# A change to a kernel

A Trainium2 kernel in Tile. Each change is traced through the code before it is run; then its result is given, and at the end why.

## The inputs

From the reference program:

~~~python
D_MODEL = 1024
BATCH = 1
SEQ = 1024
DEPTH = 1
DEC_BATCH = 1
DEC_SEQ = 256
PAST_LEN = 128
D_PLE = 256
D_CONV = D_MODEL // 2
D_RWKV = D_MODEL // 2
HEAD_SIZE = 64
N_HEADS = D_RWKV // HEAD_SIZE
LORA_W = 64
LORA_A = 64
LORA_G = 128
D_FF = 11 * D_MODEL // 4
NORM_EPS = 1e-6
GN_EPS = HEAD_SIZE * 1e-5
IN_SIZES = (D_CONV, D_CONV, D_CONV, D_RWKV, D_RWKV, D_RWKV,
            LORA_W + LORA_A, LORA_W + LORA_A, LORA_G, D_MODEL, D_MODEL)
IN_COLS = sum(IN_SIZES)
kernel_name = 'hybrid_bidir_conv_rwkv7_encoder'
_drawn_inputs = setup_inputs
def setup_inputs(seed: int = 0) -> dict:
    key = jax.random.key(seed)
    ks = iter(jax.random.split(key, 48))
    L = DEPTH
    def nrm(shape, scale):
        return scale * jax.random.normal(next(ks), shape, jnp.float32)
    def gain(shape):
        return 1.0 + nrm(shape, 0.05)
    return {
        'x_prompt': nrm((BATCH, SEQ, D_MODEL), 1.0),
        'x_sample': nrm((DEC_BATCH, DEC_SEQ, D_MODEL), 1.0),
        'p_prompt': nrm((DEPTH, BATCH, SEQ, D_PLE), 1.0),
        'p_sample': nrm((DEPTH, DEC_BATCH, DEC_SEQ, D_PLE), 1.0),
        'norm_mix_pre': gain((L, D_MODEL)),
        'norm_mix_post': gain((L, D_MODEL)),
        'norm_ffn_pre': gain((L, D_MODEL)),
        'norm_ffn_post': gain((L, D_MODEL)),
        'norm_ple_post': gain((L, D_MODEL)),
        'w_in': nrm((L, D_MODEL, IN_COLS), D_MODEL ** -0.5),
        'conv_w': nrm((L, 3, D_CONV), 3 ** -0.5),
        'conv_b': nrm((L, D_CONV), 0.02),
        'w_branch_a': nrm((L, D_CONV, D_MODEL), D_CONV ** -0.5),
        'shift_mu': jax.random.uniform(next(ks), (L, 2, LORA_W + LORA_A), jnp.float32, 0.2, 0.8),
        'decay_w0': -3.0 + nrm((L, 2, D_RWKV), 1.5),
        'decay_w2': nrm((L, 2, LORA_W, D_RWKV), 0.1),
        'iclr_a0': nrm((L, 2, D_RWKV), 0.5),
        'iclr_a2': nrm((L, 2, LORA_A, D_RWKV), LORA_A ** -0.5),
        'gate_g2': nrm((L, LORA_G, D_RWKV), LORA_G ** -0.5),
        'k_k': 0.85 + nrm((L, D_RWKV), 0.05),
        'k_a': 1.0 + nrm((L, D_RWKV), 0.05),
        'r_k': nrm((L, N_HEADS, HEAD_SIZE), 0.1),
        'gn_w': gain((L, D_RWKV)),
        'gn_b': nrm((L, D_RWKV), 0.02),
        'w_branch_b': nrm((L, D_RWKV, D_MODEL), D_RWKV ** -0.5),
        'w_out': nrm((L, D_MODEL, D_MODEL), D_MODEL ** -0.5),
        'w_up': nrm((L, D_MODEL, 2 * D_FF), D_MODEL ** -0.5),
        'ffn_conv_w': nrm((L, 3, 2 * D_FF), 3 ** -0.5),
        'ffn_conv_b': nrm((L, 2 * D_FF), 0.02),
        'w_down': nrm((L, D_FF, D_MODEL), D_FF ** -0.5),
        'w_ple': nrm((L, D_PLE, D_MODEL), D_PLE ** -0.5),
        'w_ple_gate': nrm((L, D_MODEL, D_MODEL), D_MODEL ** -0.5),
    }
def setup_inputs(seed=0):
    import zlib
    import numpy as np
    out = dict(_drawn_inputs(seed))
    spreads = {}
    factors = {'conv_b': 4.466,
     'decay_w2': 3.699,
     'k_k': 3.633,
     'k_a': 3.395,
     'gn_w': 3.322,
     'gn_b': 8.0,
     'ffn_conv_b': 3.845}
    for name, (base, spread) in spreads.items():
        noise = np.random.default_rng([zlib.crc32(name.encode()), seed]).standard_normal(out[name].shape)
        drawn = base * np.exp(spread * noise) if base else spread * noise
        out[name] = __import__('jax').numpy.asarray(drawn.astype(out[name].dtype))
    for name, factor in factors.items():
        out[name] = (out[name] * factor).astype(out[name].dtype)
    return out
~~~

## The kernel

This version passes the check below. Parts that the changes do not touch are left out, as marked.

~~~python
import numpy as np
import concourse.bass as bass
import concourse.tile as tile
from concourse import mybir
F32 = mybir.dt.float32
F32R = mybir.dt.float32r
AF = mybir.ActivationFunctionType
ALU = mybir.AluOpType
PSUM = bass.MemoryType.PSUM
DRAM = bass.MemoryType.DRAM
D = 1024
T = 1280
NT = 10
NCH = 20
DC = 512
# ... lines 16 to 20 left out
OFF = dict(hc=0, b=512, c=1024, r=1536, k=2048, v=2560, zf=3072, zb=3200, gd=3328,
# ... lines 22 to 51 left out
class B:
    def __init__(self, tc, I, O):
        self.tc, self.nc, self.I, self.O = tc, tc.nc, I, O
    def sb(self, pool, shape, dt=F32, tag=None, bufs=None):
        kw = {} if bufs is None else dict(bufs=bufs)
        return pool.tile(shape, dt, name=tag, tag=tag, **kw)
    def split(self, x, hi, lo, lo_eng=None, hi_eng=None):
        nc = self.nc
        (hi_eng or nc.scalar).copy(hi, x)
        (lo_eng or nc.vector).tensor_tensor(lo, x, hi.bitcast(F32), ALU.subtract)
    def weight(self, pool, src, tag, bufs, lo_eng=None, raws=2, dma=None):
        nc = self.nc
        K, M = src.shape
        kt = K // 128
        raw = self.sb(pool, [128, kt, M], F32, "raw", raws)
        lo = self.sb(pool, [128, kt, M], F32R, tag + "l", bufs)
        hi = self.sb(pool, [128, kt, M], F32R, tag + "h", bufs)
# ... lines 69 to 84 left out
    def newton(self, pool, ms, s, n, tag, V, R=None):
# ... lines 86 to 101 left out
def build(tc, I, O, dbg=None, upto=99):
    b = B(tc, I, O)
    nc = tc.nc
    sb = b.sb
    V, A, G, PE, SP = nc.vector, nc.scalar, nc.gpsimd, nc.tensor, nc.sync
# ... lines 107 to 110 left out
    def to_in(d, nm, hp, t, w=128):
# ... lines 112 to 151 left out
    bon = sb(cp, [128, NT, 8], F32, "bon")
# ... lines 153 to 161 left out
    PE, V, A, G, SP = (Pin(e) for e in free)
# ... lines 163 to 175 left out
        PE.matmul(out, sh, mh, start=k == 0, stop=False)
        PE.matmul(out, sh, ml, start=False, stop=False)
        PE.matmul(out, sl, mh, start=False, stop=k == last)
    sides = []
# ... lines 180 to 182 left out
    def run_side(n=1000, qs=(soon, sides)):
        for q in qs:
            while q and n > 0:
                q.pop(0)()
                n -= 1
    class Block:
# ... lines 189 to 195 left out
        def split(self, _):
            self.w = sb(wp, [128, 8, 128], F32R, "wh", 2), sb(wp, [128, 8, 128], F32R, "wl", 2)
            A.copy(self.w[0], self.raw)
            yield
            self.low.tensor_tensor(self.w[1], self.raw, self.w[0].bitcast(F32), ALU.subtract)
# ... lines 201 to 212 left out
    class Pair:
# ... lines 214 to 218 left out
        def split(self, p):
            return self.blocks[p].split(0)
# ... lines 221 to 232 left out
    class VBlock:
# ... lines 234 to 236 left out
        def load(self, kb):
            src = I["w_in"][0, :, OFF["v"]:OFF["v"] + DC].rearrange("(k p) (h q v) -> q k p h v", p=128, q=2, v=64)[self.par]
# ... lines 239 to 242 left out
        def split(self, kb):
            if kb == 0:
                hi, lo = sb(wp, [128, 4, 256], F32R, "wh", 2), sb(wp, [128, 4, 256], F32R, "wl", 2)
            elif self.par == 0:
                hi, lo = sb(wq, [128, 4, 256], F32R, "cvy"), sb(wq, [128, 4, 256], F32R, "cvp")
            else:
                hl = sb(wk, [128, 2, 4, 256], F32R, "ZL2")
                hi, lo = hl[:, 0], hl[:, 1]
            A.copy(hi, self.raw[kb])
            yield
            V.tensor_tensor(lo, self.raw[kb], hi.bitcast(F32), ALU.subtract)
            self.w.append((hi, lo))
# ... lines 255 to 435 left out
        raw, hi, lo = S1["lw", d], sb(p1b, [128, 2, DC], F32R, f"lw{d}h"), sb(p1b, [128, DC], F32R, f"lw{d}l")
# ... lines 437 to 439 left out
    def lora(d, hp, which):
# ... lines 441 to 448 left out
        if which == 0:
            L = sb(p1, [128, NCH, 65], F32, "o5", 4)
# ... lines 451 to 471 left out
    def conv(i):
        def begin_hc():
            cv["p"] = sb(wq, [128, 1284], F32, "cvp")
            for c in (0, 1025, 1026, 1283):
                G.memset(cv["p"][:, c:c + 1], 0.0)
# ... lines 477 to 486 left out
        def ev_b(ps, t0, n, po):
            run_side(3, (soon,))
# ... lines 489 to 499 left out
    for hp in range(4):
# ... lines 501 to 512 left out
    class Branch:
# ... lines 514 to 516 left out
        def load(self, _):
            self.raw = sb(wp, [128, 4, 128], F32, "raw", 2)
            SP.dma_start(self.raw, I[("w_branch_a", "w_branch_b")[self.which]][0, :, self.j * 128:(self.j + 1) * 128].rearrange("(k p) m -> p k m", p=128))
        def split(self, _):
            self.w = sb(wp, [128, 4, 128], F32R, "wh", 2), sb(wp, [128, 4, 128], F32R, "wl", 2)
            A.copy(self.w[0], self.raw)
            yield
            V.tensor_tensor(self.w[1], self.raw, self.w[0].bitcast(F32), ALU.subtract)
# ... lines 525 to 530 left out
        def units(self):
            (hi, lo), th, j = self.w, self.th, self.j
            for q, (t0, n) in enumerate(TTS):
                xh, xl = br[self.which][q]
                ps = sb(pmm, [128, 512], F32, "mm")[:, 0:n]
                for k in range(4):
                    mm3(ps, (hi[:, k, :], lo[:, k, :]), (xh[:, k, :], xl[:, k, :]), k, 3)
                    yield n / 512 * 0.65
# ... lines 539 to 547 left out
            else:
                run_side()
# ... lines 550 to 553 left out
    class Out:
# ... lines 555 to 557 left out
        def load(self, p):
            raw = sb(wp, [128, 2, 512], F32, "raw", 2)
            SP.dma_start(raw, I["w_out"][0, p * 256:p * 256 + 256, self.h * 512:self.h * 512 + 512].rearrange("(k p) m -> p k m", p=128))
            self.raw.append(raw)
        def split(self, p):
            if p % 2 == 0:
                tg = ("yc", "ob")[self.h] + str(p // 2)
                br["wo", self.h, p // 2] = sb(ab, [128, 4, 512], F32R, tg + "h"), sb(ab, [128, 4, 512], F32R, tg + "l")
            hi, lo = (t[:, 2 * (p % 2):2 * (p % 2) + 2, :] for t in br["wo", self.h, p // 2])
            A.copy(hi, self.raw[p])
            yield
            V.tensor_tensor(lo, self.raw[p], hi.bitcast(F32), ALU.subtract)
        def units(self):
            for i in self.tiles:
                for h in ((self.h,) if self.parts else (0, 1)):
                    yield from half_out(i, h)
                    t = turns[i][h] if i in turns else None
                    if t is not None:
                        yield from to_u2(t)
    HALF = 3
    turns = {4: (None, 0), 5: (1, None), 6: (2, 3), 8: (4, 5), 9: (6, 7)}
    def half_out(i, h):
# ... lines 580 to 583 left out
        for k in range(8):
            hi, lo = br["wo", h, k // 4]
            mm3(ps, (MG[q][:, k, 0, tk], MG[q][:, k, 1, tk]), (hi[:, k % 4, :], lo[:, k % 4, :]), k, 7)
            yield 0.65
# ... lines 588 to 594 left out
        A.activation(ps, ps, AF.Square, accum_out=br["ss", i][:, h:h + 1])
# ... lines 596 to 600 left out
    def x1(i):
        xs, S = xss[i], {}
# ... lines 603 to 605 left out
        def squares(nm, src):
            S[nm] = sb(wg, [128, 1], F32, nm + "ss", 2)
            A.activation(xs, src, AF.Square, accum_out=S[nm])
# ... lines 609 to 613 left out
        def scaled(nm, src, g):
            rs = b.newton(wg, *S[nm], 1, nm, V)
            V.scalar_tensor_tensor(xs, src, rs, g, ALU.mult, ALU.mult)
# ... lines 617 to 619 left out
        def load():
            if i + 2 < NT:
# ... lines 622 to 628 left out
    def to_u2(i):
        while ("x1", i) not in br:
            run_side(1)
        if i < 3:
            t = sb(wp, [128, 2, 4, 128], F32, "wl" if i < 2 else "wh", 2)
            U2[i] = t[:, 0], t[:, 1]
        elif i == 3:
            U2[i] = [sb(wg, [128, 4, 128], F32, nm) for nm in ("gnw", "gnb")]
        for j in range(2):
            ps = sb(pmm, [128, 4, 128], F32, "mm")
            for k in range(4):
                PE.transpose(ps[:, k, :], xss[i][:, (4 * j + k) * 128:(4 * j + k + 1) * 128], ident)
                yield 0.11
            if i < 4:
                t = U2[i][j]
            elif i < 8:
                t = sb(wq, [128, 4, 128], F32, "gth", 2)
            else:
                t = last[:, 4 * j:4 * j + 4, (i - 8) * 128:(i - 7) * 128]
            (A.copy if j else V.tensor_copy)(t, ps)
            if 3 < i < 8:
                SP.dma_start(d_u2[j * 512:(j + 1) * 512, (i - 4) * 128:(i - 3) * 128].rearrange("(k p) t -> p k t", p=128), t)
        if i == 0:
            Bt["a"] = sb(ga, [128, 4, 2, 4, 4, 64], F32R, "MG0")
        if i < 4:
            fs = sums(lambda q, h: Bt[AT[q][0]][:, AT[q][1], h, :, i:i + 1], i, 1, *(halves_of(t) for t in U2[i]))
            side(fs[0:7])
            build.extend(fs[7:])
    halves_of = lambda t: t.rearrange("p k (n h t) -> p k n h t", h=2, t=64)
    build, Bt = [], {}
    AT = {0: ("a", 0), 1: ("a", 1), 5: ("a", 2), 3: ("a", 3), 4: ("b", 0), 2: ("b", 1), 6: ("b", 2)}
    def sums(dst, i, n, t1, t2):
# ... lines 661 to 665 left out
        def split(q, x):
            def f():
                A.copy(dst(q, 0), x)
                flush()
                prev.append(lambda: V.tensor_tensor(dst(q, 1), x, dst(q, 0).bitcast(F32), ALU.subtract))
            return f
# ... lines 672 to 679 left out
        return [split(0, b11), split(1, b21), split(5, b22), split(3, b12), flush, mix, store,
                split(4, b12), split(2, b22), split(6, b21), flush]
# ... lines 682 to 689 left out
    for i in range(HALF, NT):
        items.append(Out(1, (i,), 0))
# ... lines 692 to 698 left out
    PC, at = {}, 0
    X0 = {}
    def load_x0(i):
        if i < NT:
            X0[i] = sb(wq, [128, D], F32, "cvy") if i == 4 else sb(p0, [128, D], F32, "x", 5)
            SP.dma_start(X0[i], tok("x", i))
    def stats(i):
        if i < NT:
# ... lines 707 to 709 left out
            G.tensor_scalar(ms, ss, 1.0 / D, 1e-6, ALU.mult, ALU.add)
    def root(i):
        if i < NT:
            s = S1["s", i] = sb(p0, [128, 1], F32, "s", 3)
            A.activation(s, S1["ms", i], AF.Sqrt)
            S1["rs", i] = b.newton(p0, S1["ms", i], s, 1, f"n0{i % 3}", V if i == 0 else G, V)
    def scale(i):
        if i < NT:
# ... lines 718 to 720 left out
    SP.dma_start(cst[:, 0:128], I["consts"][:, 0:128])
    SP.dma_start(gmix, I["norm_mix_pre"].broadcast_to((128, D)))
# ... lines 723 to 728 left out
    G.memset(warm, 1.0)
# ... lines 730 to 741 left out
    for i in range(NT):
# ... lines 743 to 745 left out
        if i == 2:
            SP.dma_start(cst[:, 128:], I["consts"][:, 128:C_EARLY])
            for name, n in (("conv_w", 12), ("conv_b", 4), ("shift_mu", 2), ("decay_w0", 8),
                            ("iclr_a0", 8), ("k_k", 4), ("k_a", 4), ("r_k", 4)):
                ap = I[name]
                flat = ap.rearrange({2: "a b -> (a b)", 3: "a b c -> (a b c)"}[len(ap.shape)])
                SP.dma_start(prow[at:at + n, :], flat.rearrange("(r p) -> r p", p=128))
                PC[name] = at
                at += n
            pc = lambda name, i: pcol[:, PC[name] + i:PC[name] + i + 1]
        scale(i + 1)
        pss = []
        for j in range(2):
            ps = sb(pt, [128, 4, 128], F32, "tp")
            for k in range(4):
                PE.transpose(ps[:, k, :], S1["xs", i][:, (4 * j + k) * 128:(4 * j + k + 1) * 128], ident)
            uh = U[:, 4 * j:4 * j + 4, 0, i * 128:(i + 1) * 128]
            A.copy(uh, ps)
            pss.append((ps, uh))
        for j, (ps, uh) in enumerate(pss):
# ... lines 766 to 768 left out
        if i in (2, 3):
            for _ in fill.split_next():
                pass
        if i == 6:
            ps = sb(pt, [128, 4, 128], F32, "tp")
            PE.transpose(ps[:, 0, 0:at], prow[0:at, :], ident[0:at, 0:at])
            V.tensor_copy(pcol[:, 0:at], ps[:, 0, 0:at])
# ... lines 776 to 778 left out
        if i == 6:
            raw = sb(p0, [128, DC], F32, "sm", 1)
            for par in range(2):
                SP.dma_start(raw[:, par * 256:(par + 1) * 256].rearrange("p (h v) -> p h v", v=64),
                             I["gate_g2"][0].rearrange("k (h p v) -> p k h v", p=2, v=64)[par])
# ... lines 784 to 792 left out
    SP.dma_start(cs1, I["consts"][:, C_SCAN:C_BO])
    SP.dma_start(blocks, I["consts"][:, C_BO:C_WI])
# ... lines 795 to 797 left out
    def mix(n, jobs, lead=0.0, used=0.0):
        go(lead)
        run_side()
# ... lines 801 to 813 left out
    js = [lambda i=i: g_out(i) for i in range(NT)]
# ... lines 815 to 817 left out
    for hp in range(4):
# ... lines 819 to 829 left out
    for i in (0, 4, 8):
        bonus_t(i, min(4, NT - i))
        go(0.4)
    run_side()
    close(p1b, p1, psm, pt)
    pg = pool("pg", 4, PSUM)
    pa = pool("pa", 1, PSUM)
    wg = pool("wg", 1, side="right")
    wk = pool("wk", 1, side="right")
    LS = [sb(wk, [128, 3, 8, 64], F32, f"LS{i}") for i in range(3)]
    ZL = {}
    MT = [sb(wk, [128, 8, 64], F32, f"MT{i}") for i in range(2)]
# ... lines 842 to 846 left out
    halves = [slice(0, 64), slice(64, 128)]
    def load_x(n):
# ... lines 849 to 852 left out
        for src, x in ((d_in[d], slice(0, 386)), (d_kr, slice(386, 642))):
            SP.dma_start(st[n]["X"][:, :, x], src[:, g, :].rearrange("(h p) x -> p h x", p=128))
    def load_v(n):
# ... lines 856 to 858 left out
        SV = st[n]["SV"] = sb(wk, [128, 2, 2, 4, 64], F32, "SV", 2)
        if n in (0, 8, 10, 18):
            for par in range(2):
                V.memset(SV[halves[par], chunks(n)[0], par], 0.0)
        for par in range(2):
            SP.dma_start(SV[halves[1 - par], :, par].rearrange("t c h v -> t c (h v)"), vv(d_v, g, par))
    def a_prep(n):
# ... lines 866 to 868 left out
        S = st[n]
        ld = {nm: S["X"][:, :, lo:hi].rearrange("p h (c t) -> p h c t", c=2) for nm, (lo, hi) in IN.items()}
        inc, prv = (slice(1, 65), slice(0, 64)) if d == 0 else (slice(0, 64), slice(1, 65))
        P = S["P"] = sb(wk, [128, 8, 65], F32, "P", 3)
        Pi = sb(wk, [128, 8, 64], F32, "Pi", 1)
        K = S["K"] = sb(wk, [128, 8, 128], F32, "K", 1)
        L = LS[n % 3]
# ... lines 876 to 879 left out
        fs = [lambda: A.activation(u4(Pi), ld["L"][:, :, :, inc], AF.Exp, scale=EXPC / 2),
              lambda: A.activation(u4(P), ld["L"], AF.Exp, scale=-EXPC / 2)]
        for par in range(2):
            rw, co, qo = halves[par], par * 64, (1 - par) * 64
            fs += [lambda rw=rw, co=co: V.tensor_tensor(u4(K[rw, :, co:co + 64]), ld["nb"][rw], u4(Pi[rw]), ALU.mult),
                   lambda rw=rw, qo=qo: V.tensor_tensor(u4(K[rw, :, qo:qo + 64]), ld["kd"][rw], u4(Pi[rw]), ALU.mult),
                   lambda rw=rw, par=par: V.tensor_tensor(u4(L[rw, par]), ld["kk"][rw], u4(P[rw, :, prv]), ALU.mult)]
        fs.append(lambda: V.tensor_tensor(u4(L[:, 2]), ld["r"], u4(P[:, :, inc]), ALU.mult))
        fs.append(lambda: load_x(n + 1))
        return fs
    def a_gram(n, h):
        d, g = steps[n]
        S = st[n]
        K, L, Zl, AT = S["K"], LS[n % 3], ZL[n % 3], S["AT"]
        bc = lambda c: cst[:, c:c + 64].unsqueeze(1).broadcast_to((128, 4, 64))
        MS, MQ = bc(C_MS[d]), bc(C_MQ[d])
        pss = [sb(pg, [128, 4, 128], F32, "g") for par in range(2)]
        us = slice(4 * h, 4 * h + 4)
        for u in range(4):
            for par in range(2):
                rw = halves[par]
                PE.matmul(pss[par][:, u, :], K[rw, 4 * h + u, :], L[rw, par::2 - par, 4 * h + u, :], start=True, stop=True)
        cc, qc = slice(0, 64), slice(64, 128)
        for par in range(2):
            rw, ow, co, qo, ps = halves[par], halves[1 - par], par * 64, (1 - par) * 64, pss[par]
            V.tensor_tensor(AT[rw, us], ps[rw, :, cc], MS[rw], ALU.mult)
            V.tensor_tensor(L[ow, par, us], ps[ow, :, cc], MS[ow], ALU.mult)
# ... lines 907 to 911 left out
    def a_t(n):
        K, Zl = st[n]["K"], ZL[n % 3]
        pss = [sb(pg, [128, 8, 64], F32, "g") for par in range(2)]
        for u in range(8):
            for par in range(2):
                PE.transpose(pss[par][:, u, :], K[halves[par], u, :], ident[halves[par], halves[par]])
        for par in range(2):
            A.copy(Zl[:, par, :, par * 64:par * 64 + 64], pss[par])
    def load_u(n):
# ... lines 921 to 924 left out
        SP.dma_start(st[n]["W"], I["consts"][:, C_WI:C_N].rearrange("p (c j) -> p c j", c=8))
    def b_inv(n):
        d, g = steps[n]
        S = st[n]
        Ut = S["U"]
        W = S["W"]
        for i in (range(31) if d == 0 else range(31, 0, -1)):
# ... lines 932 to 935 left out
            G.tensor_tensor(tm[:, cs, js], W[:, cs, i:i + 1].broadcast_to((128, nc_, nj)),
                            Ut[:, i:i + 1, js].broadcast_to((128, nc_, nj)), ALU.mult)
            G.tensor_tensor(W[:, cs, js], W[:, cs, js], tm[:, cs, js], ALU.add)
# ... lines 939 to 949 left out
    def b_back(n):
        d, g = steps[n]
        Mt, dW = MT[n % 2], st[n]["dW"]
        c1, c2, r1, r2 = quads(d)
        if n in (0, 1, 10, 11):
            for par in range(2):
                V.memset(Mt[r2[par], :, c1], 0.0)
        for par in range(2):
            for h in range(2):
                q = par * 2 + h
                SP.dma_start(Mt[q * 32:q * 32 + 32, :, h * 32:h * 32 + 32], dW[q * 8:q * 8 + 8].rearrange("u s j -> s u j"))
    def b_d(n):
# ... lines 962 to 964 left out
        for par in range(2):
            V.transpose(Dm[r1[par]], MT[n % 2][r1[par], :, c1])
    def b_x2(n):
        d, g = steps[n]
        S = st[n]
# ... lines 970 to 972 left out
        for u in range(8):
            for par in range(2):
                PE.matmul(ps[r2[par], u, :], S["AT"][r1[par], u, c2], S["D"][r1[par], u, :], start=True, stop=True)
        for par in range(2):
            A.copy(X2[r2[par]], ps[r2[par]])
    def b_m21(n):
        d, g = steps[n]
        S, Mt = st[n], MT[n % 2]
        c1, c2, r1, r2 = quads(d)
        ps = sb(pg, [128, 4, 128], F32, "g")[:, 0:2, :].rearrange("p a (b j) -> p (a b) j", j=32)
        for u in range(8):
            for par in range(2):
                PE.matmul(ps[r1[par], u, :], S["X2"][r2[par], u, :], Mt[r2[par], u, c2], start=True, stop=True)
        for par in range(2):
            A.copy(Mt[r1[par], :, c2], ps[r1[par]])
    def chunks(n):
        return (0, 1) if steps[n][0] == 0 else (1, 0)
    def c_p1(n, ci):
        S, c = st[n], chunks(n)[ci]
        SV, L = S["SV"], LS[n % 3]
        ps1 = sb(pa, [128, 4, 64], F32, "p1")
        for hp in range(4):
            for par in range(2):
                rw = halves[par]
# ... lines 997 to 1007 stand in the diff
        for par in range(2):
# ... lines 1009 to 1017 stand in the diff
        for par in range(2):
            A.copy(SV[halves[par], c, par], ps2[halves[par]])
    def c_z(n, ci):
        d, g = steps[n]
        S, order = st[n], chunks(n)
        c = order[ci]
        P, SV, Zl, Sc, psy = u4(S["P"]), S["SV"], ZL[n % 3], S["Sc"], S["psy"]
        pcx = 64 if d == 0 else 0
        if not (ci == 1 and n in (7, 9, 17, 19)):
            ps3 = sb(pa, [128, 4, 64], F32, "p1")
            nSV, nc_ = (SV, order[1]) if ci == 0 else (st[n + 1]["SV"], chunks(n + 1)[0])
            for hp in range(4):
                for par in range(2):
                    rw, co = halves[par], par * 64
                    PE.matmul(ps3[rw, hp, :], Zl[:, par, 2 * hp + c, co:co + 64], SV[:, c, par, hp, :], start=True, stop=True)
            V.tensor_tensor(Sc, ps3, Sc, ALU.add)
            for par in range(2):
                rw = halves[par]
                V.tensor_tensor(nSV[rw, nc_, par], Sc[rw], P[rw, :, c, pcx:pcx + 1].broadcast_to((64, 4, 64)), ALU.mult)
        for hp in range(4):
            for par in range(2):
                ow, qo = halves[1 - par], (1 - par) * 64
                PE.matmul(psy[ow, hp, :], Zl[:, par, 2 * hp + c, qo:qo + 64], SV[:, c, par, hp, :], start=False, stop=hp == 3, skip_group_check=True)
        if ci == 0:
            S["Y"] = sb(wk, [128, 2, 4, 64], F32, "Y", 1)
        A.copy(S["Y"][:, c], psy)
        if ci == 1:
            for par in range(2):
                SP.dma_start(vv(d_y[d], g, par), S["Y"][halves[1 - par]].rearrange("t c h v -> t c (h v)"))
    gnw, gnb = sb(wg, [128, DC], F32, "gnw"), sb(wg, [128, DC], F32, "gnb")
    for t, nm in ((gnw, "gn_w"), (gnb, "gn_b")):
        for par in range(2):
            SP.dma_start(t[:, par * 256:(par + 1) * 256].rearrange("p (h v) -> p h v", v=64),
                         I[nm][0].rearrange("(h p v) -> p h v", p=2, v=64)[par].unsqueeze(0).broadcast_to((128, 4, 64)))
    def gn_load(g):
# ... lines 1053 to 1055 left out
        for t, src in zip(t4, (d_y[0], d_y[1], d_v, d_g)):
            SP.dma_start(t.rearrange("t (q m) -> t q m", q=2), src[:, tk, :].rearrange("q t m -> t q m"))
        return t4
    def group_norm(g, t4):
        tk = slice(g * 128, (g + 1) * 128)
        y, y2, v, q = t4
        h8 = lambda t: t.rearrange("p (h v) -> p h v", v=64)
        bc = lambda t: t.unsqueeze(2).broadcast_to((128, 8, 64))
        V.tensor_tensor(y, y, y2, ALU.add)
        yield
        mean = sb(wg, [128, 8], F32, "gm", 2)
        V.tensor_reduce(mean, h8(y), mybir.AxisListType.X, ALU.add)
# ... lines 1068 to 1082 stand in the diff
        V.tensor_tensor(h8(y), h8(y), bc(rs), ALU.mult)
        yield
        V.tensor_tensor(y, y, gnw, ALU.mult)
        yield
        V.tensor_tensor(y, y, gnb, ALU.add)
        yield
        V.tensor_tensor(y, y, v, ALU.add)
        yield
# ... lines 1091 to 1096 left out
    run_side()
# ... lines 1098 to 1107 left out
    run_side()
# ... lines 1109 to 1126 left out
    gn = iter(())
    def gap(us, g=0):
        k = max(1, round(us / 0.8))
        for _ in range(k):
            fill.run(us * share / k)
            if g:
                next(gn, None)
    for n in range(N):
        share = max(0.0, fill.left - TAIL) / (N - n) / 18.6
        nx, nx2 = n + 1 < N, n + 2 < N
        run_side()
# ... lines 1138 to 1176 left out
        for _ in gn:
# ... lines 1178 to 1181 left out
    close(wk, pa, pg)
# ... lines 1183 to 1185 left out
    br[0] = [pair(f"yc{q}", n) for q, (t0, n) in enumerate(TTS)]
    br[1] = [pair(f"ob{q}", n) for q, (t0, n) in enumerate(TTS)]
    def stage_yc(i):
        yc = sb(ab, [128, T], F32, "aj", 3)
        SP.dma_start(yc, d_yc[i * 128:(i + 1) * 128, :])
        fs = []
        for q, (t0, n) in enumerate(TTS):
            fs += [lambda q=q, t0=t0, n=n: A.copy(br[0][q][0][:, i, :], yc[:, t0:t0 + n]),
                   lambda q=q, t0=t0, n=n: V.tensor_tensor(br[0][q][1][:, i, :], yc[:, t0:t0 + n], br[0][q][0][:, i, :].bitcast(F32), ALU.subtract)]
        return fs
    def rest(gen):
        return [lambda: next(gen, None) for _ in range(12)]
    ycs = [stage_yc(i) for i in range(3)]
    go(4.0)
    fill.pace = 0.3
    side(ycs[0] + [lambda: ycs.append(stage_yc(3))] + ycs[1] + [lambda: load_ob(0, 2)] + ycs[2] + [lambda: load_ob(2, 2)])
    side([lambda i=i: ycs[3][i]() for i in range(6)] + rest(group_norm(gl_g, gl_t)) + [lambda: load_ob(4, 4)])
    obs = {}
    def load_ob(i, n):
        while n > 0:
# ... lines 1206 to 1210 left out
            for j, t in enumerate(ts):
# ... lines 1212 to 1214 left out
    def stage_ob(i):
# ... lines 1216 to 1218 left out
        for k in range(4):
            PE.transpose(ps[:, k, :], obs[i][:, k * 128:(k + 1) * 128], ident)
        hi, lo = (t[:, :, tk] for t in br[1][q])
# ... lines 1222 to 1224 left out
    run_side()
# ... lines 1226 to 1236 left out
    for i in range(NT):
# ... lines 1238 to 1248 left out
    SP.dma_start(gpost, I["norm_mix_post"].broadcast_to((128, D)))
    SP.dma_start(gffn, I["norm_ffn_pre"].broadcast_to((128, D)))
# ... lines 1251 to 1256 left out
    NK = FF // 128
    NG = NK // 2
    visits = [(kb, (j,)) for j in range(2) for kb in range(N0)] + [(kb, (0, 1)) for kb in range(N0, NK - 2)]
    visits += [(kb, (j,)) for j in range(2) for kb in (NK - 2, NK - 1)]
    ks_ = [kb for kb, js in visits if 1 in js]
    NV, NP = len(visits), 2 * N0
    TILES = (slice(0, 4), slice(4, 10))
    raws, S3, combs, blocks, unread = {}, {}, {}, {}, {}
    def raw_pool(v):
        return (gr, "raw2") if v > 1 and v % 2 == 0 else (wp, "raw")
    def load_up(v):
        if v < NV:
# ... lines 1269 to 1277 stand in the diff
        v += NP
        if v >= NV:
            between()
            return
        (a11, a12), (a21, a22) = ((r[:, 0:4], r[:, 4:8]) for r in raws[v])
        if q == 0:
            S3[v] = sb(u5, [128, 4, 128], F32, "S3", 2)
            V.tensor_tensor(S3[v], a11, a21, ALU.subtract)
            V.tensor_tensor(a21, a21, a22, ALU.add)
        x = (a11, a12, a11, a21, S3[v], a12, a22)[q]
# ... lines 1288 to 1290 left out
        V.tensor_tensor(c[:, 1], x, c[:, 0].bitcast(F32), ALU.subtract)
        if q == 0:
            V.tensor_tensor(a11, a21, a11, ALU.subtract)
        elif q == 1:
            V.tensor_tensor(a12, a12, a11, ALU.subtract)
        elif q == 6:
# ... lines 1297 to 1303 stand in the diff
        t, x = AT[q] if j == 0 else (1, q)
        return Bt[t][:, x, s, k].rearrange("p n t -> p (n t)")
    def conv_in(v):
        if v < N0:
            return [early[:, v % 2 * 1024 + 512 * i:v % 2 * 1024 + 512 * i + 512] for i in range(2)]
        return [Ct[:, (2 * v + i) % 3, :] for i in range(2)]
    def writes(v, i):
        if v >= N0:
            assert unread.get((2 * v + i) % 3) is None
            unread[(2 * v + i) % 3] = v
            if visits[v][1] == (1,):
                SP.dma_start(conv_in(v)[i][:, 0:512], d_c[2 * (visits[v][0] % (NK - 2 - N0)) + i])
    def ends(v):
        kb, js = visits[v]
# ... lines 1318 to 1325 left out
    def plain(v, run):
        kb, (j,) = visits[v]
# ... lines 1328 to 1330 left out
        for i in range(2):
# ... lines 1332 to 1336 left out
            elif v + 1 < NP:
# ... lines 1338 to 1341 left out
            for h in range(2):
                ps = sb(pm5, [128, 512], F32, *(("X", 4), ("Y", 2))[h])[:, 0:n]
                for kh in range(2):
                    q = ((0, 3), (1, 5))[kh][h]
                    for k in range(4):
                        w = (hi, lo)
                        for s, t in ((0, 0), (0, 1), (1, 0)):
                            PE.matmul(ps, w[s][:, 4 * kh + k], right(j, q, t, k), start=kh == k == s == t == 0, stop=kh == 1 and k == 3 and s == 1)
                    run()
                    yield i, h, kh
                A.copy(tiles_of(cin, i, h, ts), ps.rearrange("p (n t) -> p n t", t=64))
        if v + 1 == NP:
            left(2)
        ends(v)
    def visit(v, between):
        kb, js = visits[v]
        cin = conv_in(v)
        X, Y, keep = {}, {}, {}
        for q in range(7):
            g = 7 * (v - NP) + q
            c = combs.pop(g)
            left(g + 3, between)
            if q in (1, 4):
                writes(v, q // 4)
            for j in js:
                ts = TILES[j]
                n = (ts.stop - ts.start) * 64
                if q == 0:
                    X[j] = sb(pm5, [128, 512], F32, "X", 4)[:, 0:n]
                elif q in (1, 3):
                    Y[j] = sb(pm5, [128, 512], F32, "Y", 2)[:, 0:n]
                ps = (X, Y)[q in (1, 3, 5)][j]
                for k in range(4):
                    for s, t in ((0, 0), (0, 1), (1, 0)):
                        PE.matmul(ps, c[:, s, k], right(j, q, t, k), start=q in (0, 1, 3) and k == s == t == 0, stop=k == 3 and s == 1, skip_group_check=True)
                pv = ps.rearrange("p (n t) -> p n t", t=64)
                if q in (0, 2, 3):
                    t = keep[q, j] = sb(u5, [128, 384], F32, "t", 5)[:, 0:n]
                    A.copy(t, ps)
                elif q == 6:
                    A.copy(tiles_of(cin, 1, 0, ts), pv)
                else:
                    i, h, t = {1: (0, 0, 0), 4: (1, 1, 3), 5: (0, 1, 2)}[q]
                    V.tensor_tensor(tiles_of(cin, i, h, ts), pv, keep[t, j].rearrange("p (n t) -> p n t", t=64), ALU.add)
            yield q
        ends(v)
    def convolved(v):
        kb, cin, hh = visits[v][0], conv_in(v), []
        cbs = kb, kb + NK
        def first(i):
            if i == 0:
                hh.append(sb(u5, [128, 2, T], F32, "h", 2))
# ... lines 1394 to 1406 left out
    fw = I["ffn_conv_w"][0].rearrange("a (r p) -> (a r) p", p=128)
    SP.dma_start(fr[:, 0, :], fw[0:128])
    SP.dma_start(fr[0:4, 1, :], fw[128:132])
    SP.dma_start(fr[4:48, 1, :], I["ffn_conv_b"][0].rearrange("(r p) -> r p", p=128))
    fill.until(len(items) - 3)
    ps = sb(pmm, [128, 512], F32, "mm")
    PE.transpose(ps[:, 0:128], fr[:, 0, :], ident)
    PE.transpose(ps[:, 128:176], fr[0:48, 1, :], ident[0:48, 0:48])
# ... lines 1415 to 1423 left out
    while fill.at < len(items) or fill.cur is not None:
# ... lines 1425 to 1430 left out
    run_side()
    dump("x1", d_x1)
    close(pm4)
    early = sb(gp, [128, 4096], F32, "MGb")
    last = early[:, 2048:4096].rearrange("p (k t) -> p k t", k=8)
    pm5 = pool("pm5", 1, PSUM, waits="tile")
    close(ab, wg, wq)
# ... lines 1438 to 1443 stand in the diff
        SP.dma_start(t, d_u2[:, (i - 4) * 128:(i - 2) * 128].rearrange("(k p) t -> p k t", p=128))
        pieces.append((i, t))
    pieces.append((8, last))
    Bt[1] = sb(u5, [128, 7, 2, 4, 6, 64], F32R, "B1")
    fs = [sums(lambda q, h, i=i: Bt[1][:, q, h, :, i - 4:i - 2], i, 2, *(halves_of(t[:, 4 * j:4 * j + 4]) for j in range(2))) for i, t in pieces]
    side(fs[0][0:5] + fs[1][0:5])
# ... lines 1450 to 1459 stand in the diff
        run_side(1)
    Ct = sb(gp, [128, 3, T], F32, "MGb")
    for v in range(N0, NP):
        if v == NP - 1:
            t1 = sb(u5, [128, 4, NT, 64], F32, "h", 2)
            SP.dma_start(t1, d_t1.rearrange("(k p) (n t) -> p k n t", p=128, t=64))
        for at in plain(v, two):
            pass
    acts, wds, araw, wraw = {}, {}, {}, {}
# ... lines 1469 to 1472 left out
    def load_down(n, to=None):
        if n < NK:
            wraw[n] = to if to is not None else sb(gr, [128, D], F32, "raw2", 2)
            SP.dma_start(wraw[n], I["w_down"][0, ks_[n] * 128:(ks_[n] + 1) * 128, :])
    def act_tile(n):
        return AC[:, n % 4] if n % 4 < 2 else WA[:, 2560 * (n % 4 - 2):2560 * (n % 4 - 1)].rearrange("p (s t) -> p s t", s=2)
    def split_act(n):
        if n < NK:
            a = acts[n] = act_tile(n)
            b.split(araw[n], a[:, 0, :], a[:, 1, :], V, A)
    def split_down(n):
        if n < NK:
            if n % 4 == 0:
                hi, lo = WA[:, 5120:6144], WA[:, 6144:7168]
            elif n % 4 == 1:
# ... lines 1488 to 1505 stand in the diff
            AC, WD = sb(gb, [128, 2, 2, T], F32R, "act"), sb(gb, [128, D], F32R, "wd")
            t = sb(ga, [128, 2, T], F32, "MG0")
            for n in range(2):
                load_act(n, t[:, n, :])
        elif v == NV - 2:
            sides[0:0] = [lambda: split_act(0), lambda: split_act(1)]
            for n in range(2):
                load_down(n, sb(raw_pool(NV - 2)[0], [128, D], F32, raw_pool(NV - 2)[1], 2))
    run_side()
    close(u5, pm5)
# ... lines 1516 to 1519 left out
    f = sb(p5, [128, NT, D], F32, "f")
# ... lines 1521 to 1527 left out
    def down(g, i):
        tk, pss = slice(i * 128, (i + 1) * 128), []
        for h in range(2):
            hs = slice(h * 512, (h + 1) * 512)
            ps = sb(pm5 if g + 1 < NG else pmm, [128, 512], F32, "mm")
            a, w = [acts[2 * g + k] for k in range(2)], [wds[2 * g + k] for k in range(2)]
            prod(ps, 2, lambda k: (a[k][:, 0, tk], a[k][:, 1, tk]), lambda k: (w[k][0][:, hs], w[k][1][:, hs]))
            pss.append(ps)
            if g + 1 < NG:
                add_down(g, i, h, ps)
        return pss
# ... lines 1539 to 1545 left out
    def load_wg():
        j = len(graws)
        if j < 10:
            raw = sb(wp, [128, D], F32, "raw", 2) if j % 4 < 2 else sb(p5, [128, D], F32, "h", 2)
            if j < 8:
                raw, h, k = raw.rearrange("p (k m) -> p k m", k=2), j // 4, j % 4 * 256
                SP.dma_start(raw, I["w_ple_gate"][0, k:k + 256, h * 512:(h + 1) * 512].rearrange("(k p) m -> p k m", p=128))
            else:
                SP.dma_start(raw, I["w_ple"][0, (j - 8) * 128:(j - 7) * 128, :])
            graws.append(raw)
    def split_wg(j):
        if j < 10:
            k = 2 * (j % 4)
            hi, lo = (WG[j // 4][:, k:k + 2, i, :] if j < 8 else wpe[:, i, j - 8, :] for i in range(2))
            b.split(graws[j], hi, lo, G, A)
            load_wg()
    for g in range(NG - 1):
        if g == NG - 2:
            for j in range(4):
# ... lines 1565 to 1572 stand in the diff
                load_down(n + 2)
            if g == NG - 2:
                if i == 6:
                    wpe = sb(gp, [128, 2, 2, D], F32R, "MGb")
                split_wg(i)
    A.activation(sb(p5, [128, 1], F32, "n3s", 2), ident[:, 0:1], AF.Sqrt)
    gf, gl = sb(wp, [128, D], F32, "wh", 2), sb(wp, [128, D], F32, "wh", 2)
    SP.dma_start(gf, I["norm_ffn_post"].broadcast_to((128, D)))
    SP.dma_start(gl, I["norm_ple_post"].broadcast_to((128, D)))
# ... lines 1582 to 1585 left out
    def p6_load(i):
        if i < NT:
            m = M[i] = {}
            m["p"] = sb(wp, [128, 256], F32, "raw", 2)
            SP.dma_start(m["p"], I["p_prompt"][0, 0, toks(i), :] if i < 8 else I["p_sample"][0, 0, toks(i - 8), :])
# ... lines 1591 to 1604 left out
    def transposed(src, nk, dst):
        for j in range(0, nk, 4):
            n = min(4, nk - j)
            ps = sb(pm, [128, 4, 128], F32, "tp", 2)[:, 0:n]
            for k in range(n):
                PE.transpose(ps[:, k, :], src[:, (j + k) * 128:(j + k + 1) * 128], ident)
# ... lines 1611 to 1615 left out
    def turn_p(i):
        if i < NT:
            pT = M[i]["pT"] = pTs[:, i % 2]
            transposed(M[i]["p"], 2, pT)
    def gated(i):
        xT = M[i]["xT"]
        t = M[i]["t"] = sb(wp, [128, D], F32, "wl", 2)
        for h in range(2):
# ... lines 1624 to 1626 left out
            if h == 0:
                turn_p(i + 1)
    def embedded(i):
        pT, t = M[i]["pT"], M[i]["t"]
        for h in range(2):
# ... lines 1632 to 1635 left out
            if i == NT - 1:
                squares(i, f"n4{h}", t[:, hs])
    def finish_last():
        i = NT - 1
# ... lines 1640 to 1644 left out
        for h, e in ((0, G), (1, V)):
# ... lines 1646 to 1653 left out
        SP.dma_start(O["y_prompt"][0, toks(i), :] if i < 8 else O["y_sample"][0, toks(i - 8), :], t)
    def last_adds(i, pss):
        for h, ps in enumerate(pss):
            add_down(NG - 1, i, h, ps)
    close(pm5)
# ... lines 1659 to 1676 stand in the diff
        if i == NT:
            finish_last()
            break
        if i > 0:
            squares(i - 1, "n4", M[i - 1]["t"])
            root(i - 1, "n4", 4e-6)
        if i + 1 < NT:
# ... lines 1684 to 1690 stand in the diff
            turn(i + 1)
        else:
            A.activation(sb(p5, [128, 1], F32, "n3s", 2), ident[:, 0:1], AF.Sqrt)
        embedded(i)
    close(p5, wp, gb, gr, ga, gp, pm, pmm, cp, dr)
SCRATCH = 1024
_INS = ['x_prompt', 'x_sample', 'p_prompt', 'p_sample', 'norm_mix_pre', 'norm_mix_post',
        'norm_ffn_pre', 'norm_ffn_post', 'norm_ple_post', 'w_in', 'conv_w', 'conv_b',
        'w_branch_a', 'shift_mu', 'decay_w0', 'decay_w2', 'iclr_a0', 'iclr_a2', 'gate_g2',
        'k_k', 'k_a', 'r_k', 'gn_w', 'gn_b', 'w_branch_b', 'w_out', 'w_up', 'ffn_conv_w',
        'ffn_conv_b', 'w_down', 'w_ple', 'w_ple_gate']
_OUTS = [('y_prompt', (1, 1024, 1024)), ('y_sample', (1, 256, 1024))]
def kernel(**inputs):
# ... lines 1704 to 1706 left out
    arrays, I, O = {}, {}, {}
    for name in _INS:
        a = np.ascontiguousarray(inputs[name])
        arrays[f"in_{name}"] = a
        I[name] = nc.dram_tensor(f"in_{name}", a.shape, mybir.dt.from_np(a.dtype), kind="ExternalInput").ap()
    c = constants()
    arrays["in_consts"] = c
    I["consts"] = nc.dram_tensor("in_consts", c.shape, F32, kind="ExternalInput").ap()
    for name, shape in _OUTS:
        O[name] = nc.dram_tensor(f"out_{name}", shape, F32, kind="ExternalOutput").ap()
    with tile.TileContext(nc) as tc:
        build(tc, I, O)
    r = run_bass_kernel_spmd(nc, [arrays], core_ids=[0])
    return tuple(r.results[0][f"out_{name}"] for name, _ in _OUTS)
~~~

## The check

Each version is built for the chip and then run in the instruction-level simulator with its race detector on. The run must end, and the outputs must be finite and agree with the reference within bounds. A version can fail by a data race, a semaphore race, a deadlock, NaN or inf, wrong values, a read of memory that it has not written, or a refusal by the build. The simulator fills memory that was never written with NaN and refuses most reads of bytes that still belong to an earlier tile. Tile gives a tile its slot at its first write; tiles of one tag take their slots in the order in which the code first writes them, while other ready work may be reordered; a deadlock over slots is found when the kernel is built.

## Change 1, to the kernel above

~~~diff
--- before.py
+++ after.py
@@ -997,11 +997,6 @@
                 PE.matmul(ps1[rw, hp, :], L[:, par, 2 * hp + c, :], SV[:, c, par, hp, :], start=True, stop=True)
         R = S["R"] = sb(wk, [128, 4, 64], F32, "R", 1)
         A.copy(R, ps1)
-        psy = S["psy"] = sb(pa, [128, 4, 64], F32, "y")
-        for hp in range(4):
-            for par in range(2):
-                rw, ow = halves[par], halves[1 - par]
-                PE.matmul(psy[ow, hp, :], L[rw, 2, 2 * hp + c, :], SV[rw, c, par, hp, :], start=hp == 0, stop=False, skip_group_check=True)
     def c_keep(n, ci):
         S, c = st[n], chunks(n)[ci]
         Sc = S["Sc"] = sb(wk, [128, 4, 64], F32, "Sc", 1)
@@ -1009,9 +1004,13 @@
             A.copy(Sc[halves[par]], S["SV"][halves[par], c, par])
     def c_sa(n, ci):
         S, c = st[n], chunks(n)[ci]
-        SV, Mt = S["SV"], MT[n % 2]
+        SV, Mt, L = S["SV"], MT[n % 2], LS[n % 3]
         ps2 = sb(pa, [128, 4, 64], F32, "p1")
+        psy = S["psy"] = sb(pa, [128, 4, 64], F32, "y")
         for hp in range(4):
+            for par in range(2):
+                rw, ow = halves[par], halves[1 - par]
+                PE.matmul(psy[ow, hp, :], L[rw, 2, 2 * hp + c, :], SV[rw, c, par, hp, :], start=hp == 0, stop=False, skip_group_check=True)
             for par in range(2):
                 rw = halves[par]
                 PE.matmul(ps2[rw, hp, :], Mt[rw, 2 * hp + c, :], S["R"][rw, hp, :], start=True, stop=True)
@@ -1068,15 +1067,17 @@
         V.tensor_scalar(mean, mean, 1.0 / 64, None, ALU.mult)
         yield
         V.tensor_tensor(h8(y), h8(y), bc(mean), ALU.subtract)
+        yield
         A.activation(y2, y, AF.Square)
         yield
         yield
         var = sb(wg, [128, 8], F32, "gv", 2)
         V.tensor_reduce(var, h8(y2), mybir.AxisListType.X, ALU.add)
         V.tensor_scalar(var, var, 1.0 / 64, 64e-5, ALU.mult, ALU.add)
+        V.tensor_tensor(h8(v), h8(v), bc(bon[:, g, :]), ALU.mult)
+        yield
         s = sb(wg, [128, 8], F32, "grs")
         A.activation(s, var, AF.Sqrt)
-        V.tensor_tensor(h8(v), h8(v), bc(bon[:, g, :]), ALU.mult)
         yield
         rs = b.newton(wg, var, s, 8, "gr", V)
         yield
@@ -1269,9 +1270,13 @@
             raws[v] = []
             for vb in range(2):
                 c = (visits[v][0] + vb * NK) * 128
+                src = I["w_up"][0, :, c:c + 128].rearrange("(k p) m -> p k m", p=128)
+                if v == 2 and vb == 0:
+                    raws[v].append(S2)
+                    continue
                 pl, tg = raw_pool(v)
                 r = sb(pl, [128, 8, 128], F32, tg, 2)
-                SP.dma_start(r, I["w_up"][0, :, c:c + 128].rearrange("(k p) m -> p k m", p=128))
+                SP.dma_start(r, src)
                 raws[v].append(r)
     def left(g, between=lambda: None):
         v, q = divmod(g, 7)
@@ -1297,7 +1302,11 @@
             load_up(v + 2)
     def block(v, i):
         hi, lo = blocks[v, i] = sb(wp, [128, 8, 128], F32R, "wh", 2), sb(wp, [128, 8, 128], F32R, "wl", 2)
-        b.split(raws[v][i], hi, lo, V, A)
+        if isinstance(raws[v][i], list):
+            for h, r in enumerate(raws[v][i]):
+                b.split(r, hi[:, 4 * h:4 * h + 4], lo[:, 4 * h:4 * h + 4], V, A)
+        else:
+            b.split(raws[v][i], hi, lo, V, A)
         if i == 1:
             load_up(v + 2 if v else 1)
     def right(j, q, s, k):
@@ -1438,6 +1447,10 @@
     u5 = pool("u5", 1, side="right", waits="tile")
     for shape, tg, n in (([128, 384], "t", 5), ([128, 4, 128], "S3", 2)):
         sb(u5, shape, F32, tg, n)
+    S2 = [sb(u5, [128, 4, 128], F32, "S3", 2) for _ in range(2)]
+    for h, r in enumerate(S2):
+        c = visits[2][0] * 128
+        SP.dma_start(r, I["w_up"][0, h * 512:h * 512 + 512, c:c + 128].rearrange("(k p) m -> p k m", p=128))
     pieces = []
     for i in (4, 6):
         t = sb(u5, [128, 8, 256], F32, "h", 2)
@@ -1450,10 +1463,10 @@
     one, two = lambda: run_side(1), lambda: run_side(2)
     for v in range(N0):
         for at in plain(v, one):
-            if v == 0 and at in ((0, 1, 1), (1, 1, 0)):
-                for _ in to_u2(8 + at[0]):
+            if (v, at) in ((0, (0, 1, 1)), (1, (0, 0, 1))):
+                for _ in to_u2(8 + v):
                     pass
-                if at[0]:
+                if v:
                     load_up(2)
                     side(fs[2] + fs[0][5:] + fs[1][5:])
     while len(sides) > 12:
@@ -1488,18 +1501,21 @@
                 hi, lo = WA[:, 7168:8192], WD
             else:
                 lo, hi = sb(wp, [128, D], F32R, "wl", 2), sb(wp, [128, D], F32R, "wh", 2)
-            b.split(wraw[n], hi, lo, V if n < 2 else G, A)
+            b.split(wraw[n], hi, lo, V if n < 4 else G, A)
             wds[n] = hi, lo
+    spread = iter((1, 1, 2, 1, 1, 2, 2))
     for v in range(NP, NV):
-        for q in visit(v, two):
+        for q in visit(v, (lambda: run_side(next(spread))) if v == NV - 4 else two):
             if v == NP and q == 0:
                 b.split(t1[:, :, 0:4], Bt["a"][:, 3, 0], Bt["a"][:, 3, 1], V, A)
+            if v == NP and q == 1:
                 b.split(t1[:, :, 4:10], Bt[1][:, 3, 0], Bt[1][:, 3, 1], V, A)
             if v == NV - 1 and q in (3, 4):
                 if q == 3:
                     WA = sb(ga, [128, 8192], F32R, "MG0")
                 split_down(q - 3)
-        run_side(len(sides) - 12)
+        if v != NV - 4:
+            run_side(len(sides) - 12)
         if v == NV - 3:
             close(gb)
             gb = pool("gd", 1, side="left", waits="tile")
@@ -1565,8 +1581,8 @@
                 load_wg()
         for i in range(NT):
             down(g, i)
-            if i in (2, 5):
-                n = 2 * g + 2 + (i == 5)
+            if i in ((2, 5) if g else (5, 8)):
+                n = 2 * g + 2 + (i > (2, 5)[g == 0])
                 split_act(n)
                 split_down(n)
                 load_act(n + 3)
@@ -1659,18 +1675,19 @@
     pm = pool("pm6", 1, PSUM, waits="tile")
     p6_load(0)
     p6_load(1)
-    for i in range(4):
+    LEAD = 5
+    for i in range(LEAD):
         last_adds(i, down(NG - 1, i))
         if i == 0:
             squares(0, "n3", f[:, 0, :])
             root(0, "n3", 1e-6)
-        if i == 1:
-            turn_p(0)
         if i == 2:
             to_x2(0)
+        if i == 3:
+            turn_p(0)
     turn(0)
     for i in range(NT + 1):
-        pss = down(NG - 1, i + 4) if i + 4 < NT else []
+        pss = down(NG - 1, i + LEAD) if i + LEAD < NT else []
         if i + 1 < NT:
             squares(i + 1, "n3", f[:, i + 1, :])
             root(i + 1, "n3", 1e-6)
@@ -1684,7 +1701,7 @@
             to_x2(i + 1)
         if i > 0:
             finish(i - 1)
-        last_adds(i + 4, pss)
+        last_adds(i + LEAD, pss)
         p6_load(i + 2)
         gated(i)
         if i + 1 < NT:
~~~

### Trace

1. The hunks, in order.
   - `c_p1`/`c_sa`: the four-by-two `psy` matmuls (pool `pa`, tag "y") move from after `R` to the `ps2` loop.
   - `group_norm`: one `yield` is added after the mean subtraction, the `bon` multiply moves above the `Sqrt`, and one `yield` is added after it.
   - `load_up`: for v == 2, vb == 0, the raw becomes the list `S2`.
   - `block`: splits a list raw in two halves.
   - `S2`: two [128,4,128] tiles of tag "S3" in `u5`, loaded from `w_up`.
   - Plain loop: `to_u2(9)` and `load_up(2)` move from v = 0 to v = 1.
   - `split_down` engine choice, `spread`, the split of `t1`, and the skipped drain at NV-4.
   - `down` loop: staging points for g = 0 move from (2,5) to (5,8).
   - Tail: `LEAD` = 5 replaces 4, and `turn_p(0)` moves to i == 3.

2. `psy` move. Does the later matmul still see the old state in `SV`? It reads `SV[rw, c, par, hp, :]` with `rw = halves[par]`. The overwrite `A.copy(SV[halves[par], c, par], ps2[halves[par]])` comes after the loop in code, so Tile makes it wait for those reads. `L` is now fetched in `c_sa` as `LS[n % 3]`, the buffer `c_p1` used.

3. Zero regions of `psy`. hp = 0, par = 0 starts on partitions 64-127; hp = 0, par = 1 starts on 0-63. The Trainium skill's PSUM page has `first_mm` clear bits in the bank on the quadrants written, so neither start clears the other's bits. hp = 1..3 write fresh columns with clear bits. `ps2` is another tile, hence another bank, so its repeated starts leave `psy` alone. The "y" slot is freed by `A.copy(S["Y"][:, c], psy)` in `c_z`, which consumes the finished group. Closed on the printed lines; the call order in 1138-1176 is left out.

4. `group_norm`, dataflow. `v` is multiplied by `bc(bon[:, g, :])` before `V.tensor_tensor(y, y, v, ALU.add)` either way. `y2` is written by `A.activation(y2, y, AF.Square)` before the reduction. `var` is complete before the `Sqrt`. The arithmetic is unchanged.

5. `group_norm`, who advances it? In the scan there is `next(gn, None)` in `gap`, then `for _ in gn:`, which exhausts a generator whatever its length. The last group is different: `rest(group_norm(gl_g, gl_t))`, with `return [lambda: next(gen, None) for _ in range(12)]`. That is exactly twelve advances, and the diff does not touch this 12. The question is whether twelve still reach the end.

6. Count the yields before the change: after `y + y2` (1), after the mean scaling (2), after `Square` (3, 4), after `Sqrt` and the `bon` multiply (5), after `newton` (6), after `rs` (7), after `gnw` (8), after `gnb` (9), after `+ v` (10). Advance 11 enters lines 1091-1096, and advance 12 passes one more yield there. The passing code therefore had two advances for the tail.

7. Count after the change: `y + y2` (1), mean scaling (2), subtraction (3, new), `Square` (4, 5), `bon` multiply (6, new), `Sqrt` (7), `newton` (8), `rs` (9), `gnw` (10), `gnb` (11), `+ v` (12). Advance 12 runs `V.tensor_tensor(y, y, v, ALU.add)` and stops at the following `yield`. No thirteenth advance exists: the generator is built inside the argument of `rest`, and nothing else holds it. Lines 1091-1096 are never executed for `gl_g`.

8. What is lost? `y, y2, v, q = t4` unpacks the gate `q`, and no printed line of the function uses it. No printed line of the function delivers `y` anywhere either. Both must therefore stand in the tail: the gate multiply and the hand-over of the group's 128 tokens to what `load_ob` fetches. The exact lines are left out. `side([...] + rest(...) + [lambda: load_ob(4, 4)])` puts a load right behind the twelve advances; the `load_ob` that fetches the group's rows, there or in left-out lines, is issued although the group's result was never stored.

9. What does the load of the group's rows meet? For these tokens the destination has no writer if it is a DRAM scratch of its own, as `d_yc` is for the other branch. The bytes are then never-written memory, and `stage_ob` transposes them into `br[1]`. If the tail stored in place over one of the loaded tensors, the values would instead be finite and ungated. The scratch's name is in left-out lines, so this choice is not fully settled; a separate scratch fits the printed style (`d_yc`, `d_u2`, `d_c`, `d_x1`).

10. `S2`. The two tiles take the two "S3" slots after the two placeholder requests. `raws[2]` becomes [list, tile]; `block(2, 0)` splits halves `hi[:, 0:4]` and `hi[:, 4:8]`. Source rows `h * 512:h * 512 + 512` under `(k p)` give k = 0..3 and 4..7, matching the full view. `left` indexes `raws[v][0:4]` as a tile only for v >= NP. The real `S3[v]` tiles come in `left` after the block reads. Closed, given NP = 2 * N0 above 2, since N0 is left out.

11. Moved `to_u2(9)`. It writes `last`, columns 2048-4095 of `early`, while `conv_in(v)` for v < N0 uses columns 0-2047, so they are disjoint. `fs[2]`, which reads piece 8, is queued right after `to_u2(9)`. `load_up(2)` needs one `gr` "raw2" tile. The queued jobs still precede the `while len(sides) > 12` drain.

12. `spread` has seven entries and `visit` yields seven times. Whether `between` is called more often lies in `left`, which calls `between()` only for v >= NV. NV-4 reaches g + 3 past its end only into v = NV-3, so `next(spread)` is called only from the loop if `two` is the default route; the lambda is otherwise passed to `visit` as `between` and `left(g + 3, between)` invokes it only at v >= NV.

13. Correction to 12: the second argument of `visit` is only that `between`, so at NV-4 it is not reached from the printed lines, and `spread` is not exhausted there. `split_down` on V is an SBUF operation legal for VectorE.

14. `LEAD` = 5. The first loop adds tiles 0-4, the main loop tiles 5-9 (`i + LEAD < NT`), so each is added once. `last_adds(i + LEAD, [])` iterates nothing. `turn_p(0)` at i == 3 still precedes `embedded(0)`. For g = 0, i = 5 gives n = 2 and i = 8 gives n = 3, ahead of g = 1.

15. Weighing: the other hunks close on printed lines. The twelve fixed advances against twelve visible yields drop the last group's tail on every schedule. The forecast is that the second-branch load reads rows that nobody wrote, caught as an uninitialised read; NaN in the output or finite wrong values are the alternatives if the report comes later or the store was in place.

Verdict before the run: it reads memory that it has not written, or goes out of bounds (chance of passing: 4 in 100).

### Result

The version produced NaN or inf.

~~~text
NonfiniteError: d_ob_64 has 65536 nan elements, 100%
~~~

## Trying a fix

Steps 5 to 8 found this fault. The message's `d_ob_64` is likely the scratch filled by the unreached tail; its 65536 elements equal 128 tokens by `DC` = 512. `rest` must supply fourteen advances, which keeps both added yields.

~~~diff
--- before.py
+++ after.py
@@ -1196,5 +1196,5 @@
         return fs
     def rest(gen):
-        return [lambda: next(gen, None) for _ in range(12)]
+        return [lambda: next(gen, None) for _ in range(14)]
     ycs = [stage_yc(i) for i in range(3)]
     go(4.0)
~~~

Advances 13 and 14 stand where advances 11 and 12 stood before, so the last group is stored before its rows are loaded. Surplus advances are harmless through `next(gen, None)`. The two extra queue entries fall before a full `run_side()`. The build already completed, so `spread` and the slots held there; a later wrong value or race could still have been hidden by the NaN. Chance of passing: 90 in 100.

The patched version passed the check.

The run confirms that fourteen advances bring the last group's rows in and that the whole change passes; it was not run on a chip. The patch cures the fault and gives up nothing of the change. That two advances suffice for the tail, and that it stores the group, rests on left-out lines. A loop that exhausts the generator would serve in `rest` too, at the cost of its spacing. No hunk was tested alone.

## Why change 1 failed

A generator runs only as far as it is advanced: the code after its k-th yield, the added ones counted, is entered only by advance k + 1. Python sets this rule, not the chip. Before the change, ten yields left two of the twelve advances for the tail; groups driven from the scan are protected by `for _ in gn:`. By the code, a chip would be harmed too: these tokens would carry whatever the scratch held.

The trace in hindsight. The forecast reached the right cause but named the symptom as an unwritten read; the check reported NaN, an alternative listed in step 15. Steps 5 to 7 decided it, and their recount holds.

Step 12 is false in "`next(spread)` is called only from the loop": the loop never calls it, since the lambda is passed to `visit` and on to `left`; step 13 corrects this. Step 12's claim that `left` "calls `between()` only for v >= NV" is also unsupported, since lines 1288-1290, inside `left`, are left out. So is step 13's conclusion that `spread` "is not exhausted there"; the patched version's pass shows only that the run did not stop on it.

Step 15 is false in "the other hunks close on printed lines": step 3 leans on a left-out call order and step 10 on a left-out `N0`. Step 6's "passes one more yield there" is a guess about the left-out tail.

The result speaks to step 9's doubt: a block wholly NaN fits a separate scratch that was never written, and not a store in place over a loaded tensor.

To carry over. When a change adds yields to a generator, find every place that advances it by a fixed count, and recount whether the last advance still reaches the code after the final yield; a loop that exhausts the generator elsewhere hides the shortfall.
